# A change to a kernel

A Trainium2 kernel in Tile for eight cores. Each change is traced through the code before it is run; then its result is given, and at the end why.

## The inputs

From the reference program:

~~~python
D_MODEL = 1024
BATCH = 1
SEQ = 256
DEPTH = 2
FOX_HEADS = 8
FOX_HEAD_DIM = 64
FOX_W = FOX_HEADS * FOX_HEAD_DIM
FORGET_BIAS_MEAN = 3.0
FORGET_W_SCALE = 0.1
RET_HEADS = 8
RET_QK_DIM = 64
RET_V_DIM = 128
RET_QK_W = RET_HEADS * RET_QK_DIM
RET_V_W = RET_HEADS * RET_V_DIM
RET_CHUNK = 128
MLA_HEADS = 8
MLA_Q_RANK = 384
MLA_KV_RANK = 256
MLA_NOPE_DIM = 64
MLA_ROPE_DIM = 32
MLA_V_DIM = 64
MLA_QK_DIM = MLA_NOPE_DIM + MLA_ROPE_DIM
MLA_V_W = MLA_HEADS * MLA_V_DIM
N_BRANCHES = 3
Q_BLOCK = 128
ROPE_THETA = 10000.0
RMS_EPS = 1e-6
D_FF = 3584
N_EXPERTS = 8
TOP_K = 2
N_DENSE = (DEPTH + 1) // 2
N_MOE = DEPTH // 2
IN_SPLITS = (FOX_W, FOX_W, FOX_W, FOX_HEADS,
             RET_QK_W, RET_QK_W, RET_V_W, RET_V_W,
             MLA_Q_RANK, MLA_KV_RANK, MLA_ROPE_DIM,
             N_BRANCHES * D_MODEL)
D_IN = 3 * FOX_W + FOX_HEADS + 2 * RET_QK_W + 2 * RET_V_W + MLA_Q_RANK + MLA_KV_RANK + MLA_ROPE_DIM + N_BRANCHES * D_MODEL
~~~

The reference program's inputs, by name, type and shape, before any split over the cores:

~~~text
x: bfloat16 [1, 256, 1024]
norm_mix_w: bfloat16 [2, 1024]
w_in: bfloat16 [2, 1024, 8360]
fox_f_bias: bfloat16 [2, 8]
ret_gn_w: bfloat16 [2, 1024]
mla_q_norm_w: bfloat16 [2, 384]
mla_kv_norm_w: bfloat16 [2, 256]
mla_w_uq: bfloat16 [2, 384, 768]
mla_w_uk: bfloat16 [2, 256, 512]
mla_w_uv: bfloat16 [2, 256, 512]
w_br_fox: bfloat16 [2, 512, 1024]
w_br_ret: bfloat16 [2, 1024, 1024]
w_br_mla: bfloat16 [2, 512, 1024]
w_out: bfloat16 [2, 1024, 1024]
norm_ffn_w: bfloat16 [2, 1024]
dense_w_gate: bfloat16 [1, 1024, 3584]
dense_w_up: bfloat16 [1, 1024, 3584]
dense_w_down: bfloat16 [1, 3584, 1024]
moe_w_router: bfloat16 [1, 1024, 8]
moe_w_gate: bfloat16 [1, 8, 1024, 3584]
moe_w_up: bfloat16 [1, 8, 1024, 3584]
moe_w_down: bfloat16 [1, 8, 3584, 1024]
final_norm_w: bfloat16 [1024]
~~~

## The kernel

This version passes the check below. Parts that the changes do not touch are left out, as marked.

~~~python
import numpy as np
import ml_dtypes
import concourse.bass as bass
from concourse import mybir
BF = mybir.dt.bfloat16
F16 = mybir.dt.float16
F32 = mybir.dt.float32
I32 = mybir.dt.int32
A = mybir.AluOpType
AF = mybir.ActivationFunctionType
AX = mybir.AxisListType
G8 = [list(range(8))]
ALL = ("core_a", "core_b", "hbm")
EPS = 1e-6
NKT = 8
O_FQ, O_FK, O_FV, O_FF = 0, 512, 1024, 1536
O_RQ, O_RK, O_RV, O_RG = 1544, 2056, 2568, 3592
O_LAT, O_GL = 4616, 5288
def input_shard_spec():
    return {
        "ret_gn_w": (None, ALL),
        "mla_w_uq": (None, None, ALL),
# ... lines 23 to 36 left out
    ident = np.eye(128, dtype=np.float16)
    pos = np.arange(256, dtype=np.float32)
    def cs(d):
        inv = 10000.0 ** (-np.arange(0, d, 2, dtype=np.float32) / d)
        ang = pos[:, None] * inv[None, :].astype(np.float32)
        return np.cos(ang).T, np.sin(ang).T
# ... lines 43 to 54 left out
KRING = 30
WARM_AG = 13
AHEAD = 3.0
AHEAD_MOE = 8
WARM_MOE = {26: 1}
GATES = [14, 36, 43, 51, 67, 69, 77, 84, 112, 123, 134]
def kernel(tc, ins, outs):
# ... lines 62 to 67 left out
    mm = nc.tensor.matmul
    V, P, S = nc.vector, nc.gpsimd, nc.scalar
    def use_exp():
        S.preload_act_table_set("natural_log_exp_and_others")
    def use_silu():
        S.preload_act_table(AF.Silu)
# ... lines 74 to 78 left out
    def dma(out, in_):
        stream.append((out, in_))
    def feed(upto=10 ** 6, after=None, ahead=AHEAD):
        sync = mybir.DependencyInfo(mybir.DependencyClass.Sync, mybir.DependencyReason.DATA)
        while len(inflight) < upto:
# ... lines 84 to 95 left out
            if j:
                tc.add_manual_dep(i.ins, inflight[j - 1][0].ins.name, sync)
            if after is not None:
                tc.add_manual_dep(i.ins, after.ins.name, sync)
# ... lines 100 to 102 left out
    with ExitStack() as es:
# ... lines 104 to 108 left out
        def ps(b, dt=F32, shape=None):
            return pp.tile(shape or [128, 512], dt, name="ps%d" % b, tag="ps%d" % b)
        warmbank = pp.tile([128, 512], F32, name="warm", tag="warm")
        def blk():
            return wp.tile([128, 2048], BF, name="blk", tag="blk")
        x_all = ap.tile([128, 2, 1024], BF, name="x_all", tag="latA")
# ... lines 115 to 117 left out
        ch = cp.tile([128, 1152], F16, name="ch")
        nc.sync.dma_start(out=ch[:, 0:128], in_=d_ch[:, 0:128])
        cb = cp.tile([128, 256], BF, name="cb")
        nrow = cp.tile([58, 128], BF, name="nrow")
        nkv = cp.tile([8, 2, 128], BF, name="nkv")
        rot = cp.tile([32, 512], F16, name="rot")
# ... lines 124 to 133 left out
        fb = cp.tile([128, 2, 8], BF, name="fb")
        gd(out=fb[:], in_=ins["fox_f_bias"][:, :].partition_broadcast(128))
        gd(out=nkv[0:7, :, 64:100], in_=ins["mla_kv_norm_w"][:, 0:252].rearrange("l (r p) -> r l p", p=36))
        gd(out=nkv[7:8, :, 64:68], in_=ins["mla_kv_norm_w"][:, 252:256].unsqueeze(0))
        x_own = ap.tile([32, 1024], BF, name="x_own", tag="sg")
        dtab = cp.tile([128, 256], F16, name="dtab")
        W = []
        for l in range(2):
# ... lines 142 to 147 left out
            def load_q():
                dma(out=w["uq"], in_=ins["mla_w_uq"][l].rearrange("(r p) c -> p r c", p=48))
            def load_kv(nm):
                dma(out=w[nm][:, 0:7, :], in_=ins["mla_w_" + nm][l, 0:252, :].rearrange("(r p) c -> p r c", p=36))
                dma(out=w[nm][0:4, 7, :], in_=ins["mla_w_" + nm][l, 252:256, :])
# ... lines 153 to 155 left out
            w["lat"] = t[:, 0:672].rearrange("p (k c) -> p k c", k=8)
            for c0, off, n in ((0, O_LAT, 48), (48, O_LAT + 384, 36)):
                dma(out=w["lat"][:, :, c0:c0 + n], in_=wi[:, :, bass.ds(pid * n + off, n)])
            if l:
                load_q()
                load_kv("uk")
                load_kv("uv")
            def seg(v, c0, off, n):
                h = 4 if n > 64 else 8
                for k in range(0, 8, h):
                    dma(out=v[:, k:k + h, c0:c0 + n], in_=wi[:, k:k + h, bass.ds(off, n)])
            w["qk"] = blk()[:].rearrange("p (k c) -> p k c", k=8)
            seg(w["qk"], 128, pid * 64 + O_RQ, 64)
# ... lines 169 to 197 left out
            if l == 0:
# ... lines 199 to 213 left out
                wd = [v0[:, 0:1024], v0[:, 1024:2048], v1[:, 0:1024], v1[:, 1024:2048]]
            else:
                wr = t[:, 1024:1088].rearrange("p (k c) -> p k c", k=8)
                dma(out=wr, in_=ins["moe_w_router"][0].rearrange("(k p) e -> p k e", p=128))
            W.append(w)
        NPRE = 20
        moe = []
# ... lines 221 to 223 left out
        def next_block():
            if len(moe) == 42 or NPRE + len(moe) >= KRING + ring["released"]:
                return False
            c, kind = divmod(len(moe), 3)
            t = blk()
            if kind < 2:
                v = t[:].rearrange("p (k c) -> p k c", k=8)
                for k0 in range(0, 8, 2):
                    dma(v[:, k0:k0 + 2, :], (mg_, mu_)[kind][:, k0:k0 + 2, 256 * c:256 * c + 256])
            else:
                v = t[:].rearrange("p (k c) -> p k c", k=2)
                for k0 in range(2):
                    for i in (0, 512):
                        dma(v[:, k0, i:i + 512], md_[:, 2 * c + k0, i:i + 512])
            moe.append(v)
            return True
        gates_ = iter(GATES)
        def gate(after):
            feed(next(gates_, 10 ** 6), after)
        def release(n):
            ring["released"] = n
        feed(next(gates_))
        ident, p1 = ch[:, 0:128], ch[:, 128:256]
        cosR, sinR = ch[:, 256:512], ch[:, 512:768]
        cosM, sinM = [ch[:, c:c + 64].rearrange("p (b d) -> p b d", b=2).unsqueeze(1) for c in (768, 832)]
        negu = ch[:, 896:1152]
        identb, maskb = cb[:, 0:128], cb[:, 128:256]
        lincl = cp.tile([32, 128], F16, name="lincl")
        iota = cp.tile([128, 256], F16, name="iota")
        rep_ = cp.tile([32, 2, 4, 32], F16, name="rep")
        def tables():
            V.tensor_copy(rep_[:].rearrange("p i q t -> p (i q) t"), ident[0:32, 0:32].unsqueeze(1).broadcast_to([32, 8, 32]))
            V.tensor_scalar(rep_[:, 1, 1::2, :], rep_[:, 0, 1::2, :], -1.0, None, op0=A.mult)
            pR = ps(5)
            for i in range(2):
                mm(pR[:, 256 * i:256 * i + 256], lhsT=rep_[:, i].rearrange("p q t -> p (q t)"), rhs=rot[:, 256 * i:256 * i + 256], start=True, stop=True)
            S.copy(ch[:, 256:768], pR[:])
        def tables2():
            swap = lambda t: t.rearrange("p (b h i) -> p b h i", h=2, i=32)
            for h in range(2):
                V.tensor_copy(swap(p1)[:, :, h, :], swap(ident)[:, :, 1 - h, :])
            V.tensor_scalar(negu[:, 128:256], negu[:, 0:128], 1.0, None, op0=A.add)
            V.tensor_tensor(maskb, negu[:, 0:128], ident, op=A.add)
            V.tensor_scalar(maskb, maskb, 1e30, None, op0=A.mult)
        def tables3():
            V.tensor_scalar(lincl[:].rearrange("p (q t) -> p q t", q=4), negu[0:32, 0:32].unsqueeze(1).broadcast_to([32, 4, 32]), -1.0, None, op0=A.mult)
            pI = ps(5)
            mm(pI[:, 0:128], lhsT=onesh[:], rhs=negu[:, 0:128], start=True, stop=True)
            for i in range(2):
                V.tensor_scalar(iota[:, 128 * i:128 * i + 128], pI[:, 0:128], -1.0, 128.0 * i, op0=A.mult, op1=A.add)
        onesh = cp.tile([128, 128], F16, name="onesh")
        V.memset(onesh[:], 1.0)
        onesb = cp.tile([128, 128], BF, name="onesb")
        V.memset(onesb[:], 1.0)
        ones = cp.tile([128, 128], F32, name="ones")
        V.memset(ones[:], 1.0)
        wz = cp.tile([128, 512], BF, name="wz")
        V.memset(wz[:], 0.0)
        onqk = cp.tile([128, 2, 2], BF, name="onqk")
# ... lines 283 to 286 left out
        latS = cp.tile([128, 256], F16, name="latS")
        V.memset(latS[:], 0.0)
        zero8 = cp.tile([128, 8], F16, name="zero8")
        V.memset(zero8[:], 0.0)
        ukv = cp.tile([128, 8, 160], F16, name="ukv")
        V.memset(ukv[64:128], 0.0)
        nc.gpsimd.dma_start(out=ukv[68:100, 7, 0:32], in_=d_kr[:, :])
        epst = cp.tile([128, 1], F32, name="epst")
        V.memset(epst[:], EPS)
        def rstd_of(out, ss, n):
            t = ap.tile(list(ss.shape), F32, name="lnv", tag="lnv")
            S.activation(t[:], ss, AF.Ln, bias=epst[0:ss.shape[0], :], scale=1.0 / n)
            S.activation(out, t[:], AF.Exp, scale=-0.5)
        def warm(n):
            for _ in range(n):
                mm(warmbank[:], lhsT=onesb[:], rhs=wz[:], start=True, stop=True)
        ss = ap.tile([128, 3], F32, name="ss0")
        junk = ap.tile([128, 1024], F32, name="junk", tag="sqA")
        S.activation(junk[:], x_all[:, 0, :], AF.Square, accum_out=ss[:, 0:1])
        S.activation(junk[:, 0:512], x_all[:, 1, 0:512], AF.Square, accum_out=ss[:, 2:3])
        xst = ap.tile([128, 6], F32, name="xst")
        xmv = ap.tile([128, 2], F32, name="xmv")
# ... lines 309 to 311 left out
        V.tensor_scalar(ss[:, 1:2], xmv[:, 0:1], 512.0, ss[:, 2:3], op0=A.mult, op1=A.add)
        V.tensor_copy(identb, ident)
        warm(8)
        rs = ap.tile([128, 2], F32, name="rs0")
        rstd_of(rs[:], ss[:, 0:2], 1024)
        dgx = ap.tile([128, 2, 128], F16, name="dgx")
        for b in range(2):
            V.tensor_scalar(dgx[:, b, :], ident, rs[:, b:b + 1], None, op0=A.mult)
        nw = cp.tile([128, 58], F32, name="nw")
        pt = ps(0, BF, [128, 58])
        nc.tensor.transpose(pt[:], nrow[:], identb[0:58, 0:58])
        V.tensor_copy(nw[:], pt[:])
        gq = cp.tile([48, 16], F32, name="gq")
        V.tensor_scalar(gq[:], nw[0:48, 42:58], 96 ** -0.5, None, op0=A.mult)
        warm(5)
        hT = ap.tile([128, 8, NKT, 32], F16, name="hT", tag="hT")
        for k in range(8):
            pt = ps(1 + k % 6, F32, [128, 256])
            for b in range(2):
                mm(pt[:, 128 * b:128 * b + 128], lhsT=x_all[:, b, 128 * k:128 * k + 128], rhs=dgx[:, b, :], start=True, stop=True)
            i = pt[:].rearrange("p (r t) -> p r t", t=32)
            if k % 2:
                S.activation(hT[:, :, k, :], i, AF.Copy, scale=nw[:, k:k + 1])
            else:
                V.tensor_scalar(hT[:, :, k, :], i, nw[:, k:k + 1], None, op0=A.mult)
        def scores(s, qT, kT, decay=None):
            for b in range(2):
                o0, n = (0, 128) if b == 0 else (128, 256)
                mm(s[:, o0:o0 + n], lhsT=qT[:, 128 * b:128 * b + 128], rhs=kT[:, 0:n], start=True, stop=False)
                if decay is not None:
                    for i in range(2):
                        if b:
                            mm(s[:, o0:o0 + 128], lhsT=decay[:, i, 0, :], rhs=negu[:, 128:256], start=False, stop=False)
                        mm(s[:, o0 + n - 128:o0 + n], lhsT=decay[:, i, b, :], rhs=negu[:, 0:128], start=False, stop=False)
                mm(s[:, o0 + n - 128:o0 + n], lhsT=identb, rhs=maskb, start=False, stop=True)
        COLS = ((0, 128), (128, 256))
        def softmax_max(s, tag):
            nm = ap.tile([128, 2], F32, name="nm" + tag)
            for b, (o0, n) in enumerate(COLS):
                V.tensor_reduce(nm[:, b:b + 1], s[:, o0:o0 + n], AX.X, A.max, negate=True)
            return nm
        def softmax_exp(s, nm, tag, scale=None):
            sm = ap.tile([128, 2], F32, name="sm" + tag)
            p = ap.tile([128, 384], F16, name="p" + tag)
            for b, (o0, n) in enumerate(COLS):
                S.activation(p[:, o0:o0 + n], s[:, o0:o0 + n], AF.Exp, bias=nm[:, b:b + 1], scale=1.0 if scale is None else scale[:, b:b + 1], accum_out=sm[:, b:b + 1])
            return p, sm
        def softmax_diag(sm, tag):
            V.reciprocal(sm[:], sm[:])
            dg = ap.tile([128, 2, 128], F16, name="dg" + tag)
            for b in range(2):
                V.tensor_scalar(dg[:, b, :], ident, sm[:, b:b + 1], None, op0=A.mult)
            return dg
        def attend_t(b, p, dg, tag):
            pt = ps(b, F32, [128, 384])
            for j in range(3):
                mm(pt[:, 128 * j:128 * j + 128], lhsT=p[:, 128 * j:128 * j + 128], rhs=dg[:, min(j, 1), :], start=True, stop=True)
            return pt
        def attend_c(pt, tag):
            pT = ap.tile([128, 384], F16, name="pT" + tag)
            V.tensor_copy(pT[:], pt[:])
            return pT
        def attend_v(o, pT, v, r0):
            mm(o[r0:r0 + 64, :], lhsT=v[:, 0, :], rhs=pT[:, 0:256], start=True, stop=False)
            mm(o[r0:r0 + 64, 128:256], lhsT=v[:, 1, :], rhs=pT[:, 256:384], start=False, stop=True)
        def alltoall_sum_norm(ysend, xT, wcol, name):
            yr = [ap.tile([128, 8, 128], F16, name="yr%d" % i) for i in range(2)]
            use_exp()
            with tc.collective(replica_groups=G8, shared_outs=[y[:] for y in yr], sems=2) as cc:
                n = [cc.remote_dma_broadcast_einops(yr[i][:], ysend[i][:], remote_sem=cc.sems[i], rearrange="R p S f -> S p R f") for i in range(2)]
                for i in range(2):
                    cc.wait_inc(cc.sems[i], n[i], acquire=[yr[i][:]])
            fin = name == "ffn1"
            sq = ap.tile([128, 8, 32], BF, name="sq")
            xw = ap.tile([128, 8, 32], F16 if fin else F32, name="xw" + name[-1] * fin)
            sps = ps(4, F32, [128, 32])
            accs = []
            for i, bank in enumerate((3, 6)):
                accs.append(ps(bank, F32, [128, 128]))
                for n, t in enumerate(xT):
                    mm(accs[i][:], lhsT=ident, rhs=t[:, 4 * i:4 * i + 4].rearrange("p k t -> p (k t)"), start=(n == 0), stop=False)
            warm(5 if fin else 6)
            for i, acc in enumerate(accs):
                hs = slice(4 * i, 4 * i + 4)
                a3 = acc[:].rearrange("p (k t) -> p k t", t=32)
                for r in range(8):
                    mm(acc[:], lhsT=ident, rhs=yr[i][:, r, :], start=False, stop=(r == 7))
                S.activation(sq[:, hs], a3, AF.Square)
                V.tensor_tensor(xw[:, hs], a3, nw[:, wcol + 4 * i:wcol + 4 * i + 4].unsqueeze(2).broadcast_to([128, 4, 32]), op=A.mult)
            if fin:
                for k in range(8):
                    for q in range(4):
                        mm(sps[32 * q:32 * q + 32, 0:1], lhsT=sq[:, k, :], rhs=onesb[:, 0:1], start=(k == 0), stop=(k == 7), tile_position=(0, 32 * q))
                rr = ap.tile([128, 1], F32, name="rrt")
                rstd_of(rr[:], sps[:, 0:1], 1024)
                tp = [ps(b, F16, [128, 256]) for b in (5, 0)]
                for q in range(4):
                    for i in range(2):
                        nc.tensor.transpose(tp[q // 2][32 * q:32 * q + 32, 128 * i:128 * i + 128], xw[:, 2 * q + i, :], ident)
                return tp, rr
            warm(2)
            for k in range(8):
                mm(sps[:], lhsT=onesb[:], rhs=sq[:, k, :], start=(k == 0), stop=(k == 7))
            if name == "mix1":
                warm(4)
            rr = ap.tile([128, 32], F32, name="rr")
            rstd_of(rr[:], sps[:], 1024)
            h = ap.tile([128, 8, 32], F16, name="hloc16")
            hlast = V.tensor_tensor(h[:], xw[:], rr[:].unsqueeze(1).broadcast_to([128, 8, 32]), op=A.mult)
            if name in ("mix0", "ffn0"):
                gate(hlast)
            xn = [cp.tile([128, 8, 32], F16, name="x%d_%s" % (i, name)) for i in range(2)]
            for i, acc in enumerate(accs):
                v = [t[:, 4 * i:4 * i + 4].rearrange("p k t -> p (k t)") for t in xn]
                V.tensor_copy(v[0], acc[:])
                V.tensor_tensor(v[1], acc[:], v[0], op=A.subtract)
            return xn, h
        def gather(h):
            hT = ap.tile([128, 8, NKT, 32], F16, name="hT", tag="hT")
            with tc.collective(replica_groups=G8, shared_outs=[hT[:]], sems=1) as cc:
                n = cc.remote_dma_broadcast_einops(
                    hT[:].rearrange("p r k t -> p r (k t)"), h[:].rearrange("p k t -> p (k t)"),
                    remote_sem=cc.sems[0], repeat="R p f -> S p R f")
                cc.wait_inc(cc.sems[0], n, acquire=[hT[:]])
            return hT
        def y_evac(ysend, pst, j, eng):
            o = ysend[j // 2][:].rearrange("p s (m t) -> p s m t", t=32)[:, :, 2 * (j % 2):2 * (j % 2) + 2, :]
            i = pst[:].rearrange("p (m s t) -> p s m t", m=2, t=32)
            if eng == 0:
                return V.tensor_copy(o, i)
            return S.copy(o, i)
        uqf = {}
        def fold_q(l, e):
            uqf[l] = ap.tile([48, 8, 96], F16, name="uqf")
            gql = gq[:, 8 * l:8 * l + 8].unsqueeze(2)
            e.tensor_tensor(uqf[l][:, :, 32:96], W[l]["uq"][:, :, 0:64], gql.broadcast_to([48, 8, 64]), op=A.mult)
            e.tensor_tensor(uqf[l][:, :, 0:32], W[l]["uq"][:, :, 64:96], gql.broadcast_to([48, 8, 32]), op=A.mult)
        def fold_kv(l, e):
            g = nwk[:, 8 * l:8 * l + 8].unsqueeze(2)
            for p, r in ((slice(64, 100), slice(0, 7)), (slice(64, 68), slice(7, 8))):
                n = [p.stop - p.start, r.stop - r.start, 64]
                i = slice(0, n[0])
                for c, nm in ((32, "uk"), (96, "uv")):
                    e.tensor_tensor(ukv[p, r, c:c + 64], W[l][nm][i, r], g[p, r].broadcast_to(n), op=A.mult)
        for l in range(2):
            w = W[l]
            def proj(pst, wt, c0, m):
                for k in range(NKT):
                    mm(pst, lhsT=wt[:, k, c0:c0 + m], rhs=hT[:, :, k, :], start=(k == 0), stop=(k == NKT - 1))
            def tok(rows):
                return rows.rearrange("p (b t) -> p b t", b=2)
            pst, psk = ps(0, F32, [128, 256]), ps(6, F32, [128, 256])
            for k in range(NKT):
                mm(pst[0:48, :], lhsT=w["lat"][:, k, 0:48], rhs=hT[:, :, k, :], start=(k == 0), stop=(k == NKT - 1))
                mm(psk[64:100, :], lhsT=w["lat"][:, k, 48:84], rhs=hT[:, :, k, :], start=(k == 0), stop=(k == NKT - 1))
            S.copy(latS[0:48, :], pst[0:48, :])
            payload = V.tensor_copy(latS[64:100, :], psk[64:100, :])
            gate(payload)
            if l == 0:
# ... lines 471 to 474 left out
                nwk = cp.tile([128, 16], F32, name="nwk")
# ... lines 476 to 479 left out
                fb1 = cp.tile([128, 2], F32, name="fb1")
                V.tensor_copy(fb1[:], fb[:, :, bass.ds(pidv, 1)].rearrange("p l e -> p (l e)"))
                xT = [cp.tile([128, 8, 32], F16, name="xT0")]
# ... lines 483 to 485 left out
            latA = ap.tile([128, 8, 256], F16, name="latA", tag="latA")
            with tc.collective(replica_groups=G8, shared_outs=[latA[0:100]], sems=1) as cc:
                n = cc.remote_dma_broadcast_einops(latA[0:100], latS[0:100], remote_sem=cc.sems[0], repeat="R p f -> S p R f")
                cc.wait_inc(cc.sems[0], n, acquire=[latA[0:100]])
            fv = ap.tile([128, 2, 64], F16, name="fv")
            rv = ap.tile([128, 2, 128], F16, name="rv")
            pT_ = ps(2)
            pr = ps(1, F32, [128, 256])
            def proj_t(*bs):
                for b in bs:
                    for k in range(NKT):
                        for q in range(4):
                            mm(pT_[32 * q:32 * q + 32, 200 * b:200 * b + 200], lhsT=hT[:, 4 * b + q, k, :], rhs=w["t"][:, k, 0:200],
                               start=(k == 0), stop=(k == NKT - 1), tile_position=(0, 32 * q))
            def forget():
                tv = pT_[:, 0:400].rearrange("p (b c) -> p b c", b=2)
                f1 = ap.tile([128, 2], F32, name="f1")
                fa = ap.tile([128, 2], F32, name="fa")
                V.tensor_scalar(f1[:], tv[:, :, bass.ds(pidv + 192, 1)].rearrange("p b e -> p (b e)"), fb1[:, l:l + 1], None, op0=A.add)
                V.scalar_tensor_tensor(fa[:], f1[:], -1.0, f1[:], op0=A.mult, op1=A.max)
                S.activation(fa[:], fa[:], AF.Exp, scale=-1.0)
                S.activation(fa[:], fa[:], AF.Ln, bias=1.0)
                return f1, fa
            def values():
                tv = pT_[:, 0:400].rearrange("p (b c) -> p b c", b=2)
                S.copy(fv[:], tv[:, :, 0:64])
                S.copy(rv[:], tv[:, :, 64:192])
            def forget_spread(f1, fa):
                lf = ap.tile([128, 2], F32, name="lf")
                lfh = ap.tile([128, 2, 2], F16, name="lfh")
                V.scalar_tensor_tensor(lfh[:, 0, :], f1[:], 0.0, fa[:], op0=A.min, op1=A.subtract)
                V.scalar_tensor_tensor(lf[:], f1[:], 0.0, fa[:], op0=A.min, op1=A.subtract)
                V.tensor_tensor(lfh[:, 1, :], lf[:], lfh[:, 0, :], op=A.subtract)
                lfb = ap.tile([128, 2, 2, 128], F16, name="lfb")
                for i, e in ((1, P), (0, V)):
                    e.tensor_tensor(lfb[:, i], onesh[:].unsqueeze(1).broadcast_to([128, 2, 128]),
                                    lfh[:, i].unsqueeze(2).broadcast_to([128, 2, 128]), op=A.mult)
                return lfb
            pqk = ps(3, F32, [128, 256])
# ... lines 525 to 528 left out
            def proj_fox(ks):
                for k in ks:
                    mm(pqk[:], lhsT=w["qk"][:, k, 0:128], rhs=hT[:, :, k, :], start=(k == 0), stop=(k == NKT - 1))
            t1 = ap.tile([128, 256], F16, name="t1")
            t2 = ap.tile([128, 256], F16, name="t2")
            rT = ap.tile([64, 2, 256], F16, name="rT")
            rr_ = ps(0)
            def rot_in():
                V.tensor_tensor(t1[:], pr[:], cosR, op=A.mult)
                V.tensor_tensor(t2[:], pr[:], sinR, op=A.mult)
            def rot_mm():
                for h in range(2):
                    mm(rr_[0:64, 256 * h:256 * h + 256], lhsT=ident[:, 64 * h:64 * h + 64], rhs=t1[:], start=True, stop=False)
                    mm(rr_[0:64, 256 * h:256 * h + 256], lhsT=p1[:, 64 * h:64 * h + 64], rhs=t2[:], start=False, stop=True)
            def rot_out():
                S.copy(rT[:], rr_[0:64, :].rearrange("p (h t) -> p h t", h=2))
            if l == 0:
                proj_fox(range(8))
                rot_in()
                V.tensor_copy(xT[0][:], pt[:])
            sqA = ap.tile([128, 8, 256], BF, name="sqA", tag="sqA")
# ... lines 550 to 565 left out
            if l == 0:
                rot_mm()
                proj_t(0, 1)
            else:
                proj_fox(range(8))
            U = ap.tile([128, 2, 2, 160], F16, name="U")
            xr = ap.tile([128, 2, 2, 32], F32, name="xr")
            S.copy(xr[:, 0], qtm[:, :, 0:32])
            V.tensor_copy(xr[:, 1], kvtm[:, :, 0:32])
            S.copy(U[:, 0, :, 32:96], qtm[:, :, 32:96])
            m1 = ap.tile([128, 2, 2, 32], F32, name="m1")
            m2 = ap.tile([128, 2, 2, 32], F32, name="m2")
            bc = lambda t, n: t.broadcast_to([128, 2, 2, n])
            V.tensor_tensor(m2[:, :, :, 0:16], xr[:, :, :, 16:32], bc(sinM[:, :, :, 0:16], 16), op=A.mult)
            V.tensor_tensor(m2[:, :, :, 16:32], xr[:, :, :, 0:16], bc(sinM[:, :, :, 16:32], 16), op=A.mult)
            V.tensor_tensor(m1[:], xr[:], bc(cosM, 32), op=A.mult)
            V.tensor_tensor(U[:, :, :, 0:32], m1[:], m2[:], op=A.add)
            rs4 = ap.tile([128, 2, 2], F32, name="rs4")
# ... lines 584 to 586 left out
            fqT = ap.tile([64, 256], F16, name="fqT")
            fkT = ap.tile([64, 256], F16, name="fkT")
            def fox_qkv():
                V.tensor_copy(fkT[:], pqk[64:128, :])
                S.mul(fqT[:], pqk[0:64, :], 0.125)
                for b in range(2):
                    V.tensor_scalar(U[:, 1, b, 96:160], kvtm[:, b, 96:160], rs4[:, b, 1:2], None, op0=A.mult)
# ... lines 594 to 597 left out
            mr = ap.tile([96, 2, 256], F16, name="mr")
            for b in range(2):
                nc.tensor.transpose(tpq[:, 128 * b:128 * b + 128], U[:, 0, b, 0:96], ident)
            for b in range(2):
                nc.tensor.transpose(tpk[:, 128 * b:128 * b + 128], U[:, 1, b, 0:96], ident)
            V.tensor_copy(mr[:, 0, :], tpq[:])
            S.copy(mr[:, 1, :], tpk[:])
            if l:
                rot_mm()
                fox_qkv()
                rot_out()
            else:
                lfb = forget_spread(*forget())
            sm_ = ps(4, F32, [128, 384])
# ... lines 612 to 618 left out
            aT = ap.tile([128, 384], F16, name="aT")
            def ret_scores():
                mm(sT[:, 0:256], lhsT=rT[:, 1, 0:128], rhs=rT[:, 0, :], start=True, stop=True)
                mm(sT[:, 256:384], lhsT=rT[:, 1, 128:256], rhs=rT[:, 0, 128:256], start=True, stop=True)
            def ret_decay():
                V.tensor_tensor(aT[:, 0:256], sT[:, 0:256], dtab[:], op=A.mult)
                V.tensor_tensor(aT[:, 256:384], sT[:, 256:384], dtab[:, 0:128], op=A.mult)
            if l:
# ... lines 627 to 631 left out
                ret_decay()
            else:
                ret_scores()
                ret_decay()
# ... lines 636 to 644 left out
            def ret_out():
                mm(ro[:, 0:128], lhsT=aT[:, 0:128], rhs=rv[:, 0, :], start=True, stop=True)
                mm(ro[:, 128:256], lhsT=aT[:, 128:256], rhs=rv[:, 0, :], start=True, stop=False)
                mm(ro[:, 128:256], lhsT=aT[:, 256:384], rhs=rv[:, 1, :], start=False, stop=True)
            pga = ps(1)
            gates = [(pga[:, 0:256], w["gla"], 0, k) for k in range(NKT)] + [(pga[:, 256:512], w["gla"], 128, k) for k in range(NKT)]
            gates += [(pgb[:, 0:256], w["glb"], 0, k) for k in range(NKT)]
            def fill(n):
                for _ in range(n):
                    t, wt, c0, k = gates.pop(0)
                    mm(t, lhsT=wt[:, k, c0:c0 + 128], rhs=hT[:, :, k, :], start=(k == 0), stop=(k == NKT - 1))
            eg = ap.tile([128, 256], F32, name="eg")
# ... lines 657 to 662 left out
            st = ap.tile([128, 2, 6], F32, name="st")
            mv = ap.tile([128, 2, 2], F32, name="mv")
# ... lines 665 to 670 left out
            pTm = ap.tile([128, 384], F16, name="pTm")
            S.copy(pTm[:], ptm[:])
            S.activation(eg[:], pgb[:, 256:512], AF.Exp, scale=-1.0)
            S.activation(eg[:], eg[:], AF.Ln, bias=1.0)
            S.activation(eg[:], eg[:], AF.Exp, scale=-1.0)
            gr = ap.tile([128, 2], F32, name="gr")
# ... lines 677 to 684 left out
            oS = ap.tile([128, 256], F16, name="oS")
            S.copy(oS[:], o[:])
            use_silu()
            on = ap.tile([128, 2, 128], F16, name="on")
# ... lines 689 to 692 left out
            for b in range(2):
                nc.tensor.transpose(onT[:, 128 * b:128 * b + 128], on[:, b, :], ident)
            fill(12)
            oR = ap.tile([128, 256], F16, name="oR")
            gate(V.scalar_tensor_tensor(oR[:], onT[:], nw[:, 40 + l:41 + l], eg[:], op0=A.mult, op1=A.mult))
            gt = ap.tile([128, 3, 256], F32, name="gt")
            S.activation(gt[:, 0:2, :], tok(pga[:]), AF.Tanh, scale=0.5)
            S.activation(gt[:, 2, :], pgb[:, 0:256], AF.Tanh, scale=0.5)
            oGR = ap.tile([128, 8, 256], F16, name="oGR")
            oGA = ap.tile([128, 8, 256], F16, name="oGA")
            with tc.collective(replica_groups=G8, shared_outs=[oGR[:], oGA[:]], sems=2) as cc:
                n1 = cc.remote_dma_broadcast_einops(oGA[:], oS[:], remote_sem=cc.sems[1], repeat="R p f -> S p R f")
                n0 = cc.remote_dma_broadcast_einops(oGR[:], oR[:], remote_sem=cc.sems[0], repeat="R p f -> S p R f")
                cc.wait_inc(cc.sems[1], n1, acquire=[oGA[:]])
                cc.wait_inc(cc.sems[0], n0, acquire=[oGR[:]])
            br = [ps(b, F32, [128, 256]) for b in (4, 3, 6)]
            for r in range(8):
# ... lines 710 to 714 left out
            mt_ = ap.tile([128, 3, 256], F32, name="mt", tag="mt")
            mg = ap.tile([128, 2, 256], F16, name="mg")
# ... lines 717 to 720 left out
            ysend = [ap.tile([128, 8, 128], F16, name="ysend%d" % i) for i in range(2)]
            opst = [ps(b) for b in (5, 2, 0, 1)]
            for h in range(2):
                for j in range(4):
                    for i in range(2):
                        mm(opst[j][:, 256 * i:256 * i + 256], lhsT=w["out"][:, 128 * (2 * j + i):128 * (2 * j + i) + 128], rhs=mg[:, h, :],
                           start=(h == 0 and i == 0), stop=(h == 1), skip_group_check=True)
            for j in range(4):
                o = ysend[j // 2][:].rearrange("p s (m t) -> p s m t", t=32)[:, :, 2 * (j % 2):2 * (j % 2) + 2, :]
                i = opst[j][:].rearrange("p (m s t) -> p s m t", m=2, t=32)
                if j % 2:
                    ylast = S.mul(o, i, 0.5)
                else:
                    V.tensor_scalar(o, i, 0.5, None, op0=A.mult)
            release(7 if l == 0 else 20)
            gate(ylast)
            if l == 1:
# ... lines 738 to 740 left out
            if l == 0:
                act0 = ap.tile([128, 4, 256], F16, name="act", tag="oGA")
            xT, h = alltoall_sum_norm(ysend, xT, 16 + 8 * l, "mix%d" % l)
            if l == 0:
                hT = gather(h)
# ... lines 746 to 749 left out
                ysend = [ap.tile([128, 8, 128], F16, name="ysend%d" % i) for i in range(2)]
# ... lines 751 to 757 left out
                sg = ap.tile([128, 256], F32, name="sg")
                S.activation(sg[64:128, :], pg[0:64, :], AF.Silu)
                V.tensor_tensor(act[64:128, 3, :], sg[64:128, :], pg[64:128, :], op=A.mult)
                for j in range(3):
                    pst = ps(j)
                    for (o, nm) in ((0, "g"), (256, "u")):
                        for k in range(NKT):
                            mm(pst[:, o:o + 256], lhsT=gu[nm][k][:, 128 * j:128 * j + 128], rhs=hT[:, :, k, :], start=(k == 0), stop=(k == NKT - 1))
                    sg = ap.tile([128, 256], F32, name="sg")
                    S.activation(sg[:], pst[:, 0:256], AF.Silu)
                    V.tensor_tensor(act[:, j, :], sg[:], pst[:, 256:512], op=A.mult)
                ypst = [ps(b) for b in (6, 0, 1, 2)]
                for j in range(4):
                    pst = ypst[j]
                    for ks in ((3, 0, 1), (2,)):
                        for i in range(2):
                            c = slice(128 * (2 * j + i), 128 * (2 * j + i) + 128)
                            for k in ks:
                                mm(pst[:, 256 * i:256 * i + 256], lhsT=wd[k][:, c], rhs=act[:, k, :], start=(k == 3 and i == 0), stop=(k == 2), skip_group_check=True)
                    ylast = y_evac(ysend, pst, j, j % 2)
                    if j == 1:
                        gate(ylast)
                release(13)
                gate(ylast)
                xT, h = alltoall_sum_norm(ysend, xT, 8, "ffn0")
                hT = gather(h)
                warm(WARM_AG)
            else:
# ... lines 786 to 790 left out
                for q in range(4):
                    for i in range(2):
                        nc.tensor.transpose(tps[32 * q:32 * q + 32, 128 * i:128 * i + 128], h[:, 2 * q + i, :], ident)
                htok = ap.tile([128, 256], BF, name="htok")
                hlast = S.copy(htok[:], tps[:])
                gate(hlast)
                hA = ap.tile([128, 8, 256], BF, name="hA", tag="hT")
                lg = ap.tile([128, 8], F32, name="lg")
                V.tensor_copy(lg[:], lps[:])
                lgA = ap.tile([128, 8, 8], F32, name="lgA")
                with tc.collective(replica_groups=G8, shared_outs=[lgA[:], hA[:]], sems=2) as cc:
                    n0 = cc.remote_dma_broadcast_einops(lgA[:], lg[:], remote_sem=cc.sems[0], repeat="R p f -> S p R f")
                    n1 = cc.remote_dma_broadcast_einops(hA[:], htok[:], remote_sem=cc.sems[1], repeat="R p f -> S p R f")
                    cc.wait_inc(cc.sems[0], n0, acquire=[lgA[:]])
                    cc.wait_inc(cc.sems[1], n1, acquire=[hA[:]])
                top = ap.tile([128, 8, 8], F32, name="top")
                for r in range(8):
                    V.max(top[:, r, :], lgA[:, r, :])
                le = lgA[:, :, bass.ds(pidv, 1)].rearrange("p r e -> p (r e)")
                msk = ap.tile([128, 8], F16, name="msk")
                V.tensor_tensor(msk[:], le, top[:, :, 1], op=A.is_ge)
                pre = ap.tile([128, 9], F16, name="pre")
                V.memset(pre[:, 0:1], 0.0)
                V.tensor_tensor_scan(pre[:, 1:9], msk[:], zero8[:], 0.0, A.add, A.add)
                ee = ap.tile([128, 2, 8], F32, name="ee")
# ... lines 816 to 819 left out
                pos = ps(4, F32, [128, 9])
                mm(pos[:, 0:9], lhsT=onesh[0:32, :], rhs=pre[0:32, :], start=True, stop=False)
                mm(pos[:, 0:8], lhsT=lincl[:], rhs=msk[0:32, :], start=False, stop=True)
                warm(2)
                pm1 = ap.tile([128, 8], F32, name="pm1")
                V.tensor_tensor(pm1[:], pos[:, 0:8], msk[:], op=A.mult)
                cnt = ap.tile([128, 3], I32, name="cnt")
                cf = ap.tile([128, 2], F32, name="cf")
                S.copy(cf[0:1, 0:1], pos[0:1, 8:9])
                use_silu()
                P.tensor_scalar(cf[0:1, 1:2], cf[0:1, 0:1], 128.5, 511.0, op0=A.is_gt, op1=A.mult)
# ... lines 831 to 833 left out
                Pm = ap.tile([128, 8, 256], F16, name="Pm", tag="sqA")
                hg = ap.tile([128, 8, 256], BF, name="hg", tag="latA")
                gb = [ps(3), warmbank, ps(5), ps(6)]
                sr0, sr1 = nc.tensor.shape_register(0), nc.tensor.shape_register(1)
                for r in range(8):
                    V.tensor_scalar(Pm[:, r, :], iota[:], pm1[:, r:r + 1], None, op0=A.is_equal)
                    for i in range(2):
                        for q in range(4):
                            mm(gb[q][:, 256 * i:256 * i + 256], lhsT=hA[32 * q:32 * q + 32, r, 128 * i:128 * i + 128], rhs=Pm[32 * q:32 * q + 32, r, :],
                               start=(r == 0 and i == 0), stop=(r == 7), skip_group_check=True)
                ntok = nc.tensor.value_load(cnt[0:1, 0:1], min_val=96, max_val=256)
                nsec = nc.tensor.value_load(cnt[0:1, 1:2], min_val=1, max_val=512)
                nsc = nc.tensor.value_load(cnt[0:1, 2:3], min_val=1, max_val=256)
                nc.tensor.move_shape([sr0, sr1], [[(1, ntok)], [(1, nsec)]])
                for q in range(4):
                    (S.copy if q % 2 else V.tensor_copy)(hg[:, 2 * q:2 * q + 2, :], gb[q][:].rearrange("p (i s) -> p i s", i=2))
                cwe = ap.tile([128, 8], F32, name="cwe")
                V.tensor_scalar(cwe[:], ee[:, 1, :], 1.0, None, op0=A.add)
                V.reciprocal(cwe[:], cwe[:])
                V.tensor_tensor(cwe[:], cwe[:], ee[:, 0, :], op=A.mult)
                dgw = ap.tile([32, 8, 32], F16, name="dgw")
                V.tensor_tensor(dgw[:], ident[0:32, 0:32].unsqueeze(1).broadcast_to([32, 8, 32]), cwe[0:32, :].unsqueeze(2).broadcast_to([32, 8, 32]), op=A.mult)
                yb = gb
                acts = {}
                def up(f):
                    c, j = divmod(f, 2)
                    pg = gp[f % 3]
                    gu_ = ((0, moe[3 * c]), (256, moe[3 * c + 1]))
                    order = [(k, x) for k in (0, 1, 2, 3, 6, 7, 4, 5) for x in gu_] if f == 0 else [(k, x) for x in gu_ for k in range(NKT)]
                    for n, (k, (o, wt)) in enumerate(order):
                        mm(pg[:, o:o + 256].shape_from_register(sr0), lhsT=wt[:, k, 128 * j:128 * j + 128], rhs=hg[:, k, :].shape_from_register(sr0),
                           start=(n == 0), stop=(n >= 14), skip_group_check=True)
                    sg = ap.tile([128, 256], F32, name="sgm%d" % (f % 2))
                    S.activation(sg[:], pg[:, 0:256], AF.Silu)
                    a = ap.tile([128, 256], BF, name="actm%d" % (f % 3))
                    V.tensor_tensor(a[:], sg[:], pg[:, 256:512], op=A.mult)
                    acts[f] = a
                def down(f):
                    c, j = divmod(f, 2)
                    a, wt = acts.pop(f), moe[3 * c + 2]
                    for sb in ((1, 0) if f == 27 else (0, 1)):
                        for i in range(2):
                            o, r = yb[2 * sb + i][:], wt[:, j, 512 * i:512 * i + 512]
                            if sb:
                                o, r = o.shape_from_register(sr1), r.shape_from_register(sr1)
                            mm(o, lhsT=a[:, 128 * sb:128 * sb + 128], rhs=r, start=(f == 0), stop=(f == 27), skip_group_check=True)
                for f in range(28):
                    if f in WARM_MOE:
                        spare = ps(4)
                        for _ in range(WARM_MOE[f]):
                            mm(spare[:], lhsT=onesb[:], rhs=wz[:], start=True, stop=True)
                    up(f)
                    if f > 1:
                        if f < 26:
                            down(f - 2)
                        if f == 25:
                            down(24)
                        if f % 2:
                            release(20 + 3 * (f // 2))
                            feed(ahead=AHEAD_MOE)
                    if f == 2:
                        pw = ps(4)
                        PwT = ap.tile([128, 256], F16, name="PwT")
                        PwB = ap.tile([128, 2, 256], BF, name="PwB")
                        for sb in range(2):
                            for r in range(8):
                                mm(pw[:, 256 * sb + 32 * r:256 * sb + 32 * r + 32], lhsT=Pm[0:32, r, 128 * sb:128 * sb + 128], rhs=dgw[:, r, :], start=True, stop=True)
                        V.tensor_copy(PwT[:], pw[:, 0:256])
                        V.tensor_copy(PwB[:, 0, :], pw[:, 256:512])
                        V.tensor_tensor(PwB[:, 1, :], pw[:, 256:512], PwB[:, 0, :], op=A.subtract)
                for f in (25, 26, 27):
                    down(f)
                y16 = ap.tile([128, 2, 1024], F16, name="y16", tag="oGR")
                V.tensor_copy(y16[:, 1, 0:512], yb[2][:])
                S.copy(y16[:, 1, 512:1024], yb[3][:])
                for h in range(2):
                    V.tensor_copy(y16[:, 0, 256 * h:256 * h + 256], yb[0][:, 256 * h:256 * h + 256])
                    S.copy(y16[:, 0, 512 + 256 * h:768 + 256 * h], yb[1][:, 256 * h:256 * h + 256])
                ysend = [ap.tile([128, 8, 128], F16, name="ysend%d" % i) for i in range(2)]
                nc.tensor.move_shape([sr1], [[(1, nsc)]])
                pst = [ps(j) for j in (0, 1, 2, 4)]
                def scatter(j, sb):
                    for i in range(2):
                        c, o = slice(128 * (2 * j + i), 128 * (2 * j + i) + 128), pst[j][:, 256 * i:256 * i + 256]
                        if sb == 0:
                            mm(o, lhsT=y16[:, 0, c], rhs=PwT[:], start=(i == 0), stop=False, skip_group_check=True)
                        else:
                            for h in range(2):
                                mm(o.shape_from_register(sr1), lhsT=y16[:, 1, c], rhs=PwB[:, h, :].shape_from_register(sr1), start=False, stop=(h == 1), skip_group_check=True)
                for j in range(4):
                    scatter(j, 0)
                    scatter(j, 1)
                    y_evac(ysend, pst[j], j, j % 2)
                tp, rr = alltoall_sum_norm(ysend, xT, 32, "ffn1")
                ot = ap.tile([128, 256], BF, name="ot")
                oall = ap.tile([128, 8, 256], BF, name="oall", tag="hT")
                V.tensor_scalar(ot[0:64, :], tp[0][0:64, :], rr[0:64, :], None, op0=A.mult)
                S.activation(ot[64:128, :], tp[1][64:128, :], AF.Copy, scale=rr[64:128, :])
                quads = [slice(32 * q, 32 * q + 32) for q in range(4)]
                with tc.collective(replica_groups=G8, shared_outs=[oall[q] for q in quads], sems=4) as cc:
                    n = [cc.remote_dma_broadcast_einops(oall[q], ot[q], remote_sem=cc.sems[i], repeat="R p f -> S p R f") for i, q in enumerate(quads)]
                    for i, q in enumerate(quads):
                        cc.wait_inc(cc.sems[i], n[i], acquire=[oall[q]])
                for q in range(4):
                    (nc.sync if q % 2 else nc.scalar).dma_start(
                        out=outs[0][0].rearrange("(r t) f -> t r f", r=8)[:, :, 256 * q:256 * q + 256], in_=oall[32 * q:32 * q + 32, :, :])
~~~

## The check

Each version is built for the chip and then run in the instruction-level simulator with its race detector on. The run must end, and the outputs must be finite and agree with the reference within bounds. A version can fail by a data race, a semaphore race, a deadlock, NaN or inf, wrong values, a read of memory that it has not written, or a refusal by the build. The simulator fills memory that was never written with NaN and refuses most reads of bytes that still belong to an earlier tile. Tile gives a tile its slot at its first write; tiles of one tag take their slots in the order in which the code first writes them, while other ready work may be reordered; a deadlock over slots is found when the kernel is built. The race detector takes semaphore waits and drains, with what follows from them, as order. Queue order serves between TensorE's matmuls and transposes, except in the row-tile case below; on another engine it does not order a compute instruction's write after an earlier compute instruction's read, whatever the distance. It also counts as data races, when nothing orders them, two engines on one PSUM bank and 32-partition quadrant, reads included; two matmuls from different row tiles of one tiling mode into one bank and quadrant; and two Pool instructions in which different Q7 cores both read or both write the same 16 partitions, the cores being counted from each operand's start partition. A wait on an engine's compute instruction covers its earlier compute instructions. Most reads of SBUF or PSUM bytes last written under another tensor's name are refused, padding included.

## Change 1, to the kernel above

~~~diff
--- before.py
+++ after.py
@@ -375,13 +375,14 @@
             mm(o[r0:r0 + 64, :], lhsT=v[:, 0, :], rhs=pT[:, 0:256], start=True, stop=False)
             mm(o[r0:r0 + 64, 128:256], lhsT=v[:, 1, :], rhs=pT[:, 256:384], start=False, stop=True)
         def alltoall_sum_norm(ysend, xT, wcol, name):
-            yr = [ap.tile([128, 8, 128], F16, name="yr%d" % i) for i in range(2)]
+            fin = name == "ffn1"
+            np_ = len(ysend)
+            yr = [ap.tile([128, 8, 256 // np_], F16, name="yr%d" % i + "f" * fin) for i in range(np_)]
             use_exp()
-            with tc.collective(replica_groups=G8, shared_outs=[y[:] for y in yr], sems=2) as cc:
-                n = [cc.remote_dma_broadcast_einops(yr[i][:], ysend[i][:], remote_sem=cc.sems[i], rearrange="R p S f -> S p R f") for i in range(2)]
-                for i in range(2):
+            with tc.collective(replica_groups=G8, shared_outs=[y[:] for y in yr], sems=np_) as cc:
+                n = [cc.remote_dma_broadcast_einops(yr[i][:], ysend[i][:], remote_sem=cc.sems[i], rearrange="R p S f -> S p R f") for i in range(np_)]
+                for i in range(np_):
                     cc.wait_inc(cc.sems[i], n[i], acquire=[yr[i][:]])
-            fin = name == "ffn1"
             sq = ap.tile([128, 8, 32], BF, name="sq")
             xw = ap.tile([128, 8, 32], F16 if fin else F32, name="xw" + name[-1] * fin)
             sps = ps(4, F32, [128, 32])
@@ -391,13 +392,16 @@
                 for n, t in enumerate(xT):
                     mm(accs[i][:], lhsT=ident, rhs=t[:, 4 * i:4 * i + 4].rearrange("p k t -> p (k t)"), start=(n == 0), stop=False)
             warm(5 if fin else 6)
-            for i, acc in enumerate(accs):
-                hs = slice(4 * i, 4 * i + 4)
-                a3 = acc[:].rearrange("p (k t) -> p k t", t=32)
+            w_ = 8 // np_
+            for i in range(np_):
+                hs = slice(w_ * i, w_ * i + w_)
+                c0 = 32 * (w_ * i % 4)
+                acc = accs[2 * i // np_][:, c0:c0 + 32 * w_]
+                a3 = acc.rearrange("p (k t) -> p k t", t=32)
                 for r in range(8):
-                    mm(acc[:], lhsT=ident, rhs=yr[i][:, r, :], start=False, stop=(r == 7))
+                    mm(acc, lhsT=ident, rhs=yr[i][:, r, :], start=False, stop=(r == 7), skip_group_check=True)
                 S.activation(sq[:, hs], a3, AF.Square)
-                V.tensor_tensor(xw[:, hs], a3, nw[:, wcol + 4 * i:wcol + 4 * i + 4].unsqueeze(2).broadcast_to([128, 4, 32]), op=A.mult)
+                V.tensor_tensor(xw[:, hs], a3, nw[:, wcol + w_ * i:wcol + w_ * i + w_].unsqueeze(2).broadcast_to([128, w_, 32]), op=A.mult)
             if fin:
                 for k in range(8):
                     for q in range(4):
@@ -909,7 +913,7 @@
                 for h in range(2):
                     V.tensor_copy(y16[:, 0, 256 * h:256 * h + 256], yb[0][:, 256 * h:256 * h + 256])
                     S.copy(y16[:, 0, 512 + 256 * h:768 + 256 * h], yb[1][:, 256 * h:256 * h + 256])
-                ysend = [ap.tile([128, 8, 128], F16, name="ysend%d" % i) for i in range(2)]
+                ysend = [ap.tile([128, 8, 64], F16, name="ysf%d" % i) for i in range(4)]
                 nc.tensor.move_shape([sr1], [[(1, nsc)]])
                 pst = [ps(j) for j in (0, 1, 2, 4)]
                 def scatter(j, sb):
@@ -923,7 +927,7 @@
                 for j in range(4):
                     scatter(j, 0)
                     scatter(j, 1)
-                    y_evac(ysend, pst[j], j, j % 2)
+                    (S.copy if j % 2 else V.tensor_copy)(ysend[j][:].rearrange("p s (m t) -> p s m t", t=32), pst[j][:].rearrange("p (m s t) -> p s m t", m=2, t=32))
                 tp, rr = alltoall_sum_norm(ysend, xT, 32, "ffn1")
                 ot = ap.tile([128, 256], BF, name="ot")
                 oall = ap.tile([128, 8, 256], BF, name="oall", tag="hT")
~~~

### Trace

1. Hunks in order.
 - `alltoall_sum_norm` head: `fin` moves up. `np_ = len(ysend)`; `yr` becomes `np_` tiles `[128, 8, 256 // np_]` F16, named `yr0f`..`yr3f` when `fin`; `sems=np_`, with `np_` broadcasts and waits.
 - Sum loop: `np_` pieces, each a column slice of PSUM banks 3 and 6, with `sq`, `xw` and `nw` slices of width `w_`.
 - MoE tail: `ysend` becomes four tiles `ysf0`..`ysf3`, `[128, 8, 64]` F16.
 - Evacuation: bank `pst[j]` goes whole into `ysend[j]`.

2. Names. `%` and `*` bind tighter than `+`, so `"yr%d" % i + "f" * fin` gives `yr0` or `yr0f`. `fin` is defined before that use and before `xw`. For mix0, ffn0 and mix1, `len(ysend)` is 2, so the tiles are still `yr0`, `yr1` of `[128, 8, 128]`.

3. Loop with `np_` = 2: `w_` = 4. For i=0, `hs` = 0:4, `c0` = 0 and bank index 2*0//2 = 0. For i=1, `hs` = 4:8, `c0` = 32*(4%4) = 0 and index 1. Slice 0:128 is the old whole accumulator, so the first three calls compute as before.

4. Loop with `np_` = 4: `w_` = 2. i=0: `hs` 0:2, `c0` 0, index 0. i=1: `hs` 2:4, `c0` 64, index 2//4 = 0. i=2: `hs` 4:6, `c0` 32*(4%4) = 0, index 1. i=3: `hs` 6:8, `c0` 64, index 6//4 = 1. Every column of both banks gets one piece. `yr[i][:, r, :]` has 64 columns, equal to 32*2. `nw[:, 32 + 2*i : 34 + 2*i]` broadcasts to `[128, 2, 32]`.

5. Does a sub-column accumulation add to the residual? The opening matmul over `accs[i][:]`, 128 columns wide, has `start=(n == 0)` and sets the written bits of all 128 columns. Later pieces have `start=False`, so no bit is cleared, and both halves add. Setting `stop` after piece 0 does not end piece 1: the Trainium skill's PSUM page says the last-matmul flag has no observable effect. This closes.

6. Could piece 1's matmuls on bank 3 collide with ScalarE's Square and VectorE's multiply of piece 0? They share bank and quadrants though the columns differ. Both belong to one tile, `accs[0]`, and Tile serializes two engines on one bank within a tensor. The PE waits for both reads; this costs time but leaves no conflict.

7. Evacuation layout. `pst[j]` is 512 fp32: m=2, s=8, t=32, read as `p s m t`. `ysend[j]` is `p s (m t)` with 8*2*32 = 512 elements. Channel blocks 2j and 2j+1 land in piece j, and piece i adds into `hs` 2i:2i+2, so the indices agree. j=0 and 2 run on VectorE, j=1 and 3 on ScalarE, both legal PSUM readers with SBUF outputs. Each `ysf` tile is written entirely before its send.

8. Semaphores. Each broadcast i signals `cc.sems[i]` with its own wait and `acquire`. Four semaphores in one collective is a count that the final `oall` collective already asks for (`sems=4`). Each piece has a separate one, so no wait mixes increments.

9. Space. `ysf0`..`ysf3` and `yr0f`..`yr3f` carry no `tag=`, so each name is a fresh tag. `ysend0/1` and `yr0/1` stay in use by the other calls. Each new tile is 8*64*2 = 1024 B per partition, so eight add 8192 B. Is there room? Many late tiles borrow tags (`y16` on `oGR`, `Pm` on `sqA`, `hg` on `latA`), so the sum needs forming in bytes.

10. `ap`, one slot per tag, padded to 32 B. latA, sqA, hT 12288; sg 2048 (`x_own`); ss0, xst, xmv, rs0 128; dgx 512; lnv 128; yr0/1 4096; sq 512; xw 1024; xw1 512; rrt 32; rr 128; hloc16 512; ysend0/1 4096: 26016.
 uqf 1536; fv, rv 768; f1, fa, lf, lfh 128; lfb 1024; t1, t2 1024; rT 1024; U 1280; xr, m1, m2 1536; rs4 32; fqT, fkT 1024; mr 1024; aT 768; eg 1024; st, mv 96; pTm 768; gr 32; oS, on, oR 1536: 40640.
 gt 3072; oGR, oGA 8192; mt 3072; mg 1024; htok 512; lg, lgA, top 544; msk, pre, ee 128; pm1, cnt, cf, cwe 128; dgw 512; sgm 2048; actm 1536; PwT, PwB 1536; ot 512: 63456.
 The softmax helpers, taken for two attentions with one `attend_c`, add about 3456: 66912.

11. `cp`: ch 2304, cb 512, nrow 256, nkv 512, rot 1024, fb 32, dtab 512, lincl 256, iota 512, rep 512, onesh 256, onesb 256, ones 512, wz 1024, onqk 32, latS 512, zero8 32, ukv 2560, epst 32, nw 256, gq 64, nwk 64, fb1 32, xT0 512 and six `x%d_` tiles 3072: 15648.

12. Ring: `NPRE + len(moe) >= KRING + ring["released"]` treats `blk` as `KRING` = 30 slots of 2048*2 = 4096 B: 122880. The pool line itself is left out. Sum before: 66912 + 15648 + 122880 = 205440, without any tile declared only in left-out lines, such as possible storage for `uq`, `uk` and `uv`.

13. The Trainium skill's SBUF page gives about 208 KiB usable per partition, 212992 B. Before: 205440, which leaves 7552 at most. After: 205440 + 8192 = 213632, over by 640 before any unseen tile. Pool depths above one would only worsen it. The old code fits, and the new tags do not on this count.

14. Weighing. Arithmetic, PSUM bits, bank order, layout and semaphores all close; the riskiest of them, piece 1's accumulation beside the reads of piece 0, closes by same-bank serialization. What remains is eight new unshared tags in nearly full SBUF. The count rests on the ring depth implied by `KRING`, and allocation comes before any run. The forecast is a refusal at build for lack of space.

Verdict before the run: the build refuses it (chance of passing: 21 in 100).

### Result

The version was refused by the build.

~~~text
ValueError: Not enough space for pool "act" with 73.34375 kb per partition, max_allocated=0 in MemoryType.SB. There was 72.5625 kb per partition left
Pool allocated at kernel.py:107
~~~

## Trying a fix

Steps 9, 10 and 13 found this: step 10's 66912 B plus 8192 is the demanded 73.34375 kb; 72.5625 kb is left, so 800 B are missing. The repair must recover 800; two `ysf` tiles can reuse the idle `ysend0` and `ysend1`, as the kernel did before.

~~~diff
--- before.py
+++ after.py
@@ -914,5 +914,5 @@
                     V.tensor_copy(y16[:, 0, 256 * h:256 * h + 256], yb[0][:, 256 * h:256 * h + 256])
                     S.copy(y16[:, 0, 512 + 256 * h:768 + 256 * h], yb[1][:, 256 * h:256 * h + 256])
-                ysend = [ap.tile([128, 8, 64], F16, name="ysf%d" % i) for i in range(4)]
+                ysend = [ap.tile([128, 8, 64], F16, name="ysf%d" % i, tag="ysend%d" % i) for i in range(4)]
                 nc.tensor.move_shape([sr1], [[(1, nsc)]])
                 pst = [ps(j) for j in (0, 1, 2, 4)]
~~~

Two 1024 B tiles move into existing 2048 B slots, so `act` asks for 71.34375 kb of 72.5625, leaving 1248 B. The reused slots belong to mix1's sends, which the original final exchange also waited for, so no new slot cycle appears. Each tile is written whole before its send. What could still fail is the so far unrun part: the split accumulation in banks 3 and 6, or a later pool in left-out lines needing more than 1248 B. Chance of passing: 85 in 100.

The patched version stopped with an error in the simulator.

~~~text
concourse.bass_interp.WorkerFailure: Worker process crashed during simulation: 1 (exit code 1), 2 (exit code 1), 3 (exit code 1), 4 (exit code 1), 5 (exit code 1), 6 (exit code 1), 7 (exit code 1), 8 (exit code 1)
Worker 1 raised RuntimeError: Attempt to read from psum tensor ps3_776 but that data is in the middle of an accumulation group.
(The other workers' errors are in this exception's `raised`, and on stderr.)
~~~

### A second try, on top of the first

The first fault is gone: the build now fits, and a second fault that it hid shows. The read refused is of a tile in bank 3, likely `accs[0]`. The opening matmuls on `accs[i][:]` start a group over 128 columns with `stop=False` and without `skip_group_check`. Its only `stop` sits in the `yr` matmul, to which the change added `skip_group_check=True`; likely that stop is not counted, so `S.activation(sq[:, hs], a3, AF.Square)` reads an open group. Elsewhere printed groups carry that flag on every matmul or on none. With four pieces one group would also span two reads. The repair must give each piece its own checked group: start, residual, eight sums, stop, then the reads. That removes the flag instead of spreading it.

~~~diff
--- before.py
+++ after.py
@@ -388,8 +388,6 @@
             sps = ps(4, F32, [128, 32])
             accs = []
-            for i, bank in enumerate((3, 6)):
+            for bank in (3, 6):
                 accs.append(ps(bank, F32, [128, 128]))
-                for n, t in enumerate(xT):
-                    mm(accs[i][:], lhsT=ident, rhs=t[:, 4 * i:4 * i + 4].rearrange("p k t -> p (k t)"), start=(n == 0), stop=False)
             warm(5 if fin else 6)
             w_ = 8 // np_
@@ -399,6 +397,8 @@
                 acc = accs[2 * i // np_][:, c0:c0 + 32 * w_]
                 a3 = acc.rearrange("p (k t) -> p k t", t=32)
+                for n, t in enumerate(xT):
+                    mm(acc, lhsT=ident, rhs=t[:, hs].rearrange("p k t -> p (k t)"), start=(n == 0), stop=False)
                 for r in range(8):
-                    mm(acc, lhsT=ident, rhs=yr[i][:, r, :], start=False, stop=(r == 7), skip_group_check=True)
+                    mm(acc, lhsT=ident, rhs=yr[i][:, r, :], start=False, stop=(r == 7))
                 S.activation(sq[:, hs], a3, AF.Square)
                 V.tensor_tensor(xw[:, hs], a3, nw[:, wcol + w_ * i:wcol + w_ * i + w_].unsqueeze(2).broadcast_to([128, w_, 32]), op=A.mult)
~~~

Each piece now opens and closes its own group on exactly its columns before any read. The second piece's start clears only the bank's written bits; the first piece is finished, and its data stays. Tile makes that start wait for the earlier reads of the same bank. With two pieces each bank still holds one group. No storage is added. The risk left is an unseen fault later in the run, such as in the four-way send. Chance of passing: 86 in 100.

The patched version passed the check.

The run confirms that the tag reuse and the one-group-per-piece order together pass; the patched version was not run on a chip. The patch cures both faults and keeps the four-piece exchange. That the flagged `stop` is not counted stays likely, not proven: the second patch removes the flag and splits the groups at once, so the run does not show which of the two was needed, nor that each piece must have its own checked group, as the second try says. Given up: the second piece's residual matmuls no longer precede the first piece's reads in a bank. `yr0f` to `yr3f` still hold tags of their own.

## Why change 1 failed

Without `offset=`, tiles of one pool share a slot only by tag, and in `ap` a tile without `tag=` takes its own name as its tag. New names therefore add slots beside those that the other calls keep. Before the change the last call reused the names of the earlier ones, and that protected the space.

The second fault has a rule in the simulator: an accumulation group opened by a checked matmul must be closed before its data is read. Before the change no matmul into `accs` carried `skip_group_check=True`, and each accumulator was closed by its last sum ahead of the Square. By step 5's reasoning the written bits would have made the sums right even with the group left open, so this second fault belongs to the simulator's check and not to the sums.

On a chip. The build refuses this version, so no program exists and nothing reaches a chip.

The trace in hindsight. The forecast was right, by the right cause, and steps 9 to 13 decided it. Step 10's total for `ap` matches the message exactly, although its 3456 B for the softmax helpers rested partly on left-out lines.

Step 12 took the `blk` depth from `KRING`, as the pool line is left out. Step 13's excess was a lower bound, short by 160 B.

Step 3 compared the slices but not the flag: the sums of the first three calls carry `skip_group_check=True` too, so if a flagged `stop` is not counted, its "compute as before" fails under the check already at the first call. The message does not tell which call stopped the run.

Step 4 is false in "Every column of both banks gets one piece": a bank has 512 fp32 columns, and the pieces fill the 128 of each accumulator.

Step 5 reasoned rightly about the written bits, but its "This closes" holds for the bits alone, and step 14 is false in naming the eight new tags as all that remains. Neither looked at the simulator's check of open groups, or at `skip_group_check=True` on the adding matmuls alone. With the space mended, the run stopped on that check. The patched version ran to its end with correct values, which bears out the indices, layout and semaphores of steps 4, 7 and 8.

To carry over. When a change gives tiles new names in a nearly full pool, count each name without `tag=` as an added slot while other calls keep the old ones, and add the pools up in bytes against the partition. When it splits an accumulation, follow each group that the simulator checks from its start to its stop before the first read, and do not put `skip_group_check=True` on only some of its matmuls.
